# Order of the residual scaling and the first expert-row gathers on the GpSimd queue

A Trainium2 kernel in raw Bass, reviewed for correctness before it was run.

## The reference

~~~python
import jax
import jax.numpy as jnp
from jax import lax
import numpy as np
D_MODEL = 1024
BATCH = 1
SEQ = 256
DEPTH = 1
DEC_BATCH = 1
DEC_SEQ = 64
PAST_LEN = 512
CHUNK = 64
N_META = 16
N_HEADS = 8
N_KV = 2
Q_PER_KV = N_HEADS // N_KV
HEAD_DIM = 64
D_ATTN = N_HEADS * HEAD_DIM
D_KV = N_KV * HEAD_DIM
WINDOW = 128
WIN_CHUNKS = WINDOW // CHUNK
ROPE_DIM = HEAD_DIM // 4
ROPE_THETA = 500000.0
D_RNN = D_MODEL
N_RNN_BLOCKS = 8
RNN_BLOCK = D_RNN // N_RNN_BLOCKS
CONV_W = 4
LRU_C = 8.0
N_GROUPS = 4
EXPERTS_PER_GROUP = 4
N_EXPERTS = N_GROUPS * EXPERTS_PER_GROUP
TOP_K_INNER = 2
D_EXPERT = 512
ALPHA = (2 * DEPTH) ** 0.25
BETA = (8 * DEPTH) ** -0.25
LN_EPS = 1e-5
D_IN = D_ATTN + 2 * D_KV + 2 * D_RNN + 2 * D_MODEL
IN_SPLITS = (D_ATTN, D_ATTN + D_KV, D_ATTN + 2 * D_KV, D_ATTN + 2 * D_KV + D_RNN, D_ATTN + 2 * D_KV + 2 * D_RNN)
kernel_name = 'hybrid_swa_sink_rglru_hmoe_stream_step'
def layer_norm(x, g, b):
    xf = x.astype(jnp.float32)
    mu = jnp.mean(xf, axis=-1, keepdims=True)
    var = jnp.mean(jnp.square(xf - mu), axis=-1, keepdims=True)
    y = (xf - mu) * lax.rsqrt(var + LN_EPS) * g.astype(jnp.float32) + b.astype(jnp.float32)
    return y.astype(x.dtype)
def partial_rope(x, pos):
    half = ROPE_DIM // 2
    inv_freq = ROPE_THETA ** (-jnp.arange(half, dtype=jnp.float32) / half)
    ang = pos.astype(jnp.float32)[:, None] * inv_freq[None, :]
    cos = jnp.cos(ang)[:, None, :]
    sin = jnp.sin(ang)[:, None, :]
    xr = x[..., :ROPE_DIM].astype(jnp.float32)
    x1, x2 = xr[..., :half], xr[..., half:]
    rot = jnp.concatenate([x1 * cos - x2 * sin, x2 * cos + x1 * sin], axis=-1)
    return jnp.concatenate([rot.astype(x.dtype), x[..., ROPE_DIM:]], axis=-1)
def project_in(h, w_in, b_gate, pos):
    B, T, _ = h.shape
    z = h @ w_in
    q, k, v, xr, gr, gl = jnp.split(z, IN_SPLITS, axis=-1)
    q = partial_rope(q.reshape(B, T, N_HEADS, HEAD_DIM), pos)
    k = partial_rope(k.reshape(B, T, N_KV, HEAD_DIM), pos)
    v = v.reshape(B, T, N_KV, HEAD_DIM)
    return q, k, v, xr, gr, gl + b_gate
def sink_attention(q, k, v, mask, sinks):
    B, N, Q = q.shape[:3]
    qg = q.reshape(B, N, Q, N_KV, Q_PER_KV, HEAD_DIM)
    s = jnp.einsum('bnqkgd,bnlkd->bnkgql', qg, k, preferred_element_type=jnp.float32) * (HEAD_DIM ** -0.5)
    s = jnp.where(mask[None, :, None, None], s, -jnp.inf)
    sink = sinks.astype(jnp.float32).reshape(1, 1, N_KV, Q_PER_KV, 1, 1)
    m = jnp.maximum(jnp.max(s, axis=-1, keepdims=True), sink)
    p = jnp.exp(s - m)
    p = p / (jnp.sum(p, axis=-1, keepdims=True) + jnp.exp(sink - m))
    o = jnp.einsum('bnkgql,bnlkd->bnqkgd', p.astype(v.dtype), v)
    return o.reshape(B, N * Q, D_ATTN)
def prompt_attention(q, k, v, sinks):
    B, T = q.shape[:2]
    S = T - N_META
    NC = S // CHUNK
    band = (WIN_CHUNKS + 1) * CHUNK
    o_meta = sink_attention(q[:, None, :N_META], k[:, None, :N_META], v[:, None, :N_META],
                            jnp.ones((1, N_META, N_META), bool), sinks)
    qc = q[:, N_META:].reshape(B, NC, CHUNK, N_HEADS, HEAD_DIM)
    def band_rows(x):
        xc = x[:, N_META:].reshape(B, NC, CHUNK, N_KV, HEAD_DIM)
        xp = jnp.pad(xc, ((0, 0), (WIN_CHUNKS, 0), (0, 0), (0, 0), (0, 0)))
        rows = jnp.concatenate([xp[:, j:j + NC] for j in range(WIN_CHUNKS + 1)], axis=2)
        meta = jnp.broadcast_to(x[:, None, :N_META], (B, NC, N_META, N_KV, HEAD_DIM))
        return jnp.concatenate([meta, rows], axis=2)
    kb, vb = band_rows(k), band_rows(v)
    key_chunk = jnp.arange(NC)[:, None] - WIN_CHUNKS + jnp.arange(band)[None, :] // CHUNK
    mask = jnp.concatenate([jnp.ones((NC, N_META), bool), key_chunk >= 0], axis=1)
    mask = jnp.broadcast_to(mask[:, None, :], (NC, CHUNK, N_META + band))
    o_real = sink_attention(qc, kb, vb, mask, sinks)
    return jnp.concatenate([o_meta, o_real], axis=1)
def rglru_branch(xr, gr, conv_buf, h0, conv_w, conv_b, w_a, b_a, w_x, b_x, lam):
    B, T, _ = xr.shape
    xpad = jnp.concatenate([conv_buf.astype(xr.dtype), xr], axis=1)
    xc = sum(xpad[:, j:j + T] * conv_w[j] for j in range(CONV_W)) + conv_b
    new_buf = xpad[:, -(CONV_W - 1):]
    xb = xc.reshape(B, T, N_RNN_BLOCKS, RNN_BLOCK)
    r = jax.nn.sigmoid((jnp.einsum('btnc,nce->btne', xb, w_a).reshape(B, T, D_RNN) + b_a).astype(jnp.float32))
    i = jax.nn.sigmoid((jnp.einsum('btnc,nce->btne', xb, w_x).reshape(B, T, D_RNN) + b_x).astype(jnp.float32))
    log_a = -LRU_C * r * jax.nn.softplus(-lam.astype(jnp.float32))
    a = jnp.exp(log_a)
    u = jnp.sqrt(-jnp.expm1(2.0 * log_a)) * i * xc.astype(jnp.float32)
    def step(h, au):
        a_t, u_t = au
        h = a_t * h + u_t
        return h, h
    h_last, hs = lax.scan(step, h0.astype(jnp.float32), (jnp.swapaxes(a, 0, 1), jnp.swapaxes(u, 0, 1)))
    y = jnp.swapaxes(hs, 0, 1) * jax.nn.gelu(gr.astype(jnp.float32))
    return y.astype(xr.dtype), new_buf, h_last.astype(xr.dtype)
def merge_branches(attn, rnn, gl, w_pa, w_pr, w_o):
    g = jax.nn.sigmoid(gl)
    g_attn, g_rnn = g[..., :D_MODEL], g[..., D_MODEL:]
    return (g_attn * (attn @ w_pa) + g_rnn * (rnn @ w_pr)) @ w_o
def hier_moe(x, w_group, b_group, w_router, b_router, w_gate, w_up, w_down):
    shp = x.shape
    xt = x.reshape(-1, D_MODEL)
    n = xt.shape[0]
    rows = jnp.arange(n)
    g_logits = (xt @ w_group).astype(jnp.float32) + b_group.astype(jnp.float32)
    g_prob = jax.nn.softmax(g_logits, axis=-1)
    g_idx = jnp.argmax(g_logits, axis=-1)
    g_w = g_prob[rows, g_idx][:, None]
    e_logits = jnp.einsum('nd,dge->nge', xt, w_router).astype(jnp.float32) + b_router.astype(jnp.float32)
    e_sel = e_logits[rows, g_idx]
    top_v, top_i = lax.top_k(e_sel, TOP_K_INNER)
    top_w = jax.nn.softmax(top_v, axis=-1) * g_w
    e_idx = g_idx[:, None] * EXPERTS_PER_GROUP + top_i
    combine = jnp.sum(jax.nn.one_hot(e_idx, N_EXPERTS, dtype=jnp.float32) * top_w[..., None], axis=1)
    y = jnp.zeros((n, D_MODEL), jnp.float32)
    for e in range(N_EXPERTS):
        h = jax.nn.silu(xt @ w_gate[e]) * (xt @ w_up[e])
        y = y + combine[:, e:e + 1] * (h @ w_down[e]).astype(jnp.float32)
    return y.astype(x.dtype).reshape(shp)
def setup_inputs(seed: int = 0) -> dict:
    key = jax.random.key(seed)
    keys = jax.random.split(key, 40)
    def nrm(i, shape, scale):
        return scale * jax.random.normal(keys[i], shape, jnp.float32)
    win_rows = min(WINDOW, PAST_LEN)
    a0 = jax.random.uniform(keys[20], (DEPTH, D_RNN), jnp.float32, 0.9, 0.999)
    s0 = a0 ** (1.0 / LRU_C)
    return {
        'x_prompt': nrm(0, (BATCH, SEQ, D_MODEL), 1.0),
        'x_sample': nrm(1, (DEC_BATCH, DEC_SEQ, D_MODEL), 1.0),
        'cache_meta_k': nrm(2, (DEPTH, DEC_BATCH, N_META, N_KV, HEAD_DIM), 1.0),
        'cache_meta_v': nrm(3, (DEPTH, DEC_BATCH, N_META, N_KV, HEAD_DIM), 1.0),
        'cache_win_k': nrm(4, (DEPTH, DEC_BATCH, win_rows, N_KV, HEAD_DIM), 1.0),
        'cache_win_v': nrm(5, (DEPTH, DEC_BATCH, win_rows, N_KV, HEAD_DIM), 1.0),
        'state_conv': nrm(6, (DEPTH, DEC_BATCH, CONV_W - 1, D_RNN), 1.0),
        'state_h': nrm(7, (DEPTH, DEC_BATCH, D_RNN), 0.5),
        'meta_tokens': nrm(8, (N_META, D_MODEL), 1.0),
        'ln_in_g': 1.0 + nrm(9, (D_MODEL,), 0.02),
        'ln_in_b': nrm(10, (D_MODEL,), 0.02),
        'w_in': nrm(11, (DEPTH, D_MODEL, D_IN), D_MODEL ** -0.5),
        'b_gate': nrm(12, (DEPTH, 2 * D_MODEL), 0.02),
        'attn_sinks': nrm(13, (DEPTH, N_HEADS), 0.5),
        'conv_w': nrm(14, (DEPTH, CONV_W, D_RNN), CONV_W ** -0.5),
        'conv_b': nrm(15, (DEPTH, D_RNN), 0.02),
        'w_rg_a': nrm(16, (DEPTH, N_RNN_BLOCKS, RNN_BLOCK, RNN_BLOCK), RNN_BLOCK ** -0.5),
        'b_rg_a': nrm(17, (DEPTH, D_RNN), 0.02),
        'w_rg_x': nrm(18, (DEPTH, N_RNN_BLOCKS, RNN_BLOCK, RNN_BLOCK), RNN_BLOCK ** -0.5),
        'b_rg_x': nrm(19, (DEPTH, D_RNN), 0.02),
        'lru_lambda': jnp.log(s0) - jnp.log1p(-s0),
        'w_branch_attn': nrm(21, (DEPTH, D_ATTN, D_MODEL), BETA * D_ATTN ** -0.5),
        'w_branch_rnn': nrm(22, (DEPTH, D_RNN, D_MODEL), BETA * D_RNN ** -0.5),
        'w_out': nrm(23, (DEPTH, D_MODEL, D_MODEL), BETA * D_MODEL ** -0.5),
        'ln1_g': 1.0 + nrm(24, (DEPTH, D_MODEL), 0.02),
        'ln1_b': nrm(25, (DEPTH, D_MODEL), 0.02),
        'w_group': nrm(26, (DEPTH, D_MODEL, N_GROUPS), D_MODEL ** -0.5),
        'b_group': nrm(27, (DEPTH, N_GROUPS), 0.01),
        'w_router': nrm(28, (DEPTH, D_MODEL, N_GROUPS, EXPERTS_PER_GROUP), D_MODEL ** -0.5),
        'b_router': nrm(29, (DEPTH, N_GROUPS, EXPERTS_PER_GROUP), 0.01),
        'w_gate': nrm(30, (DEPTH, N_EXPERTS, D_MODEL, D_EXPERT), D_MODEL ** -0.5),
        'w_up': nrm(31, (DEPTH, N_EXPERTS, D_MODEL, D_EXPERT), D_MODEL ** -0.5),
        'w_down': nrm(32, (DEPTH, N_EXPERTS, D_EXPERT, D_MODEL), BETA * D_EXPERT ** -0.5),
        'ln2_g': 1.0 + nrm(33, (DEPTH, D_MODEL), 0.02),
        'ln2_b': nrm(34, (DEPTH, D_MODEL), 0.02),
    }
def reference(x_prompt, x_sample, cache_meta_k, cache_meta_v, cache_win_k, cache_win_v, state_conv, state_h,
              meta_tokens, ln_in_g, ln_in_b, w_in, b_gate, attn_sinks, conv_w, conv_b, w_rg_a, b_rg_a,
              w_rg_x, b_rg_x, lru_lambda, w_branch_attn, w_branch_rnn, w_out, ln1_g, ln1_b, w_group, b_group,
              w_router, b_router, w_gate, w_up, w_down, ln2_g, ln2_b):
    B, S, _ = x_prompt.shape
    DB, TS, _ = x_sample.shape
    T = N_META + S
    meta = jnp.broadcast_to(meta_tokens.astype(x_prompt.dtype)[None], (B, N_META, D_MODEL))
    z_p = layer_norm(jnp.concatenate([meta, x_prompt], axis=1), ln_in_g, ln_in_b)
    z_s = layer_norm(x_sample, ln_in_g, ln_in_b)
    pos_p = jnp.arange(T)
    pos_s = N_META + PAST_LEN + jnp.arange(TS)
    win_p = min(WINDOW, S)
    mk_p, mv_p, wk_p, wv_p, cv_p, hh_p = [], [], [], [], [], []
    nk_s, nv_s, cv_s, hh_s = [], [], [], []
    for l in range(DEPTH):
        q, k, v, xr, gr, gl = project_in(z_p, w_in[l], b_gate[l], pos_p)
        attn = prompt_attention(q, k, v, attn_sinks[l])
        rnn, conv_new, h_new = rglru_branch(
            xr, gr, jnp.zeros((B, CONV_W - 1, D_RNN), xr.dtype), jnp.zeros((B, D_RNN), jnp.float32),
            conv_w[l], conv_b[l], w_rg_a[l], b_rg_a[l], w_rg_x[l], b_rg_x[l], lru_lambda[l])
        mix = merge_branches(attn, rnn, gl, w_branch_attn[l], w_branch_rnn[l], w_out[l])
        z_p = layer_norm(ALPHA * z_p + mix, ln1_g[l], ln1_b[l])
        z_p = layer_norm(ALPHA * z_p + hier_moe(z_p, w_group[l], b_group[l], w_router[l], b_router[l],
                                                w_gate[l], w_up[l], w_down[l]), ln2_g[l], ln2_b[l])
        mk_p.append(k[:, :N_META])
        mv_p.append(v[:, :N_META])
        wk_p.append(k[:, T - win_p:])
        wv_p.append(v[:, T - win_p:])
        cv_p.append(conv_new)
        hh_p.append(h_new)
        q, k, v, xr, gr, gl = project_in(z_s, w_in[l], b_gate[l], pos_s)
        k_all = jnp.concatenate([cache_meta_k[l].astype(k.dtype), cache_win_k[l].astype(k.dtype), k], axis=1)
        v_all = jnp.concatenate([cache_meta_v[l].astype(v.dtype), cache_win_v[l].astype(v.dtype), v], axis=1)
        attn = sink_attention(q[:, None], k_all[:, None], v_all[:, None],
                              jnp.ones((1, TS, k_all.shape[1]), bool), attn_sinks[l])
        rnn, conv_new, h_new = rglru_branch(
            xr, gr, state_conv[l], state_h[l],
            conv_w[l], conv_b[l], w_rg_a[l], b_rg_a[l], w_rg_x[l], b_rg_x[l], lru_lambda[l])
        mix = merge_branches(attn, rnn, gl, w_branch_attn[l], w_branch_rnn[l], w_out[l])
        z_s = layer_norm(ALPHA * z_s + mix, ln1_g[l], ln1_b[l])
        z_s = layer_norm(ALPHA * z_s + hier_moe(z_s, w_group[l], b_group[l], w_router[l], b_router[l],
                                                w_gate[l], w_up[l], w_down[l]), ln2_g[l], ln2_b[l])
        nk_s.append(k)
        nv_s.append(v)
        cv_s.append(conv_new)
        hh_s.append(h_new.astype(state_h.dtype))
    y_prompt = z_p[:, N_META:]
    y_sample = z_s
    meta_k_p = jnp.stack(mk_p, axis=0)
    meta_v_p = jnp.stack(mv_p, axis=0)
    win_k_p = jnp.stack(wk_p, axis=0)
    win_v_p = jnp.stack(wv_p, axis=0)
    conv_p = jnp.stack(cv_p, axis=0)
    h_p = jnp.stack(hh_p, axis=0)
    new_k_s = jnp.stack(nk_s, axis=0)
    new_v_s = jnp.stack(nv_s, axis=0)
    conv_s = jnp.stack(cv_s, axis=0)
    h_s = jnp.stack(hh_s, axis=0)
    return (y_prompt, y_sample, meta_k_p, meta_v_p, win_k_p, win_v_p, conv_p, h_p, new_k_s, new_v_s, conv_s, h_s)
_drawn_inputs = setup_inputs
def setup_inputs(seed=0):
    import zlib
    import numpy as np
    out = dict(_drawn_inputs(seed))
    spreads = {}
    factors = {'cache_meta_k': 5.906,
     'cache_meta_v': 8.0,
     'cache_win_k': 4.802,
     'cache_win_v': 3.869,
     'b_gate': 8.0,
     'attn_sinks': 64.0,
     'b_rg_a': 8.0,
     'b_rg_x': 7.805,
     'b_group': 18.352,
     'b_router': 25.609,
     'ln2_g': 8.007,
     'ln2_b': 8.066}
    for name, (base, spread) in spreads.items():
        noise = np.random.default_rng([zlib.crc32(name.encode()), seed]).standard_normal(out[name].shape)
        drawn = base * np.exp(spread * noise) if base else spread * noise
        out[name] = jnp.asarray(drawn.astype(out[name].dtype))
    for name, factor in factors.items():
        out[name] = (out[name] * factor).astype(out[name].dtype)
    return out
~~~

## The kernel before

This version passed the check below.

Parts that the change does not touch are left out, as marked.

~~~python
from contextlib import ExitStack
import numpy as np
import concourse.bass as bass
from concourse import mybir
F32 = mybir.dt.float32
F32R = mybir.dt.float32r
I32 = mybir.dt.int32
ALU = mybir.AluOpType
ACT = mybir.ActivationFunctionType
AX_X = mybir.AxisListType.X
P = 128
D = 1024
KD = D // P
SEQ, DEC, META = 256, 64, 16
NTOK = SEQ + DEC
NALL = NTOK + META
CHUNK, WIN = 64, 128
NH, NKV, HD = 8, 2, 64
HPK = NH // NKV
ROT = HD // 4
HALF = ROT // 2
THETA = 500000.0
LRU_C = 8.0
PAST = 512
CONVW = 4
QKV = (NH + 2 * NKV) * HD
ALPHA = 2.0 ** 0.25
EPS = 1e-5
NG, EPG = 4, 4
NE = NG * EPG
FE = 512
KF = FE // P
TILE_ROWS = (128, 128, DEC + META)
OUT_ROWS = (128, 128, DEC)
TP = META + SEQ
GAP = CONVW - 1
TW = TP + GAP + DEC
XPAD = TW + GAP
FIRST, REST = 64, 32
CAP = FIRST + REST
LEVELS = NTOK // CAP
NOV = 2 * NTOK // (CAP + 1)
NITEM = NE + NOV
W_COUNT, W_REST, W_BEFORE, W_TOTAL = NOV, NOV + 1, NOV + 1 + NE, NOV + 1 + 2 * NE
NWORD = W_TOTAL + 1
UNIT = KD * 256
RING = 3
U_QKV, U_XR, U_RG, U_GR, U_MERGE, U_OUT = 0, 3, 7, 8, 12, 28
NUNIT = 32
SPLIT = [*range(U_RG), *range(U_GR, U_MERGE)] + [u for u in range(U_MERGE, U_OUT) if (u - U_MERGE) % 4 < 2]
SPLIT_AT = ((9, 0), (10, 1), (11, 3))
C_XR = QKV
C_GR = C_XR + D
C_GL = C_GR + D
# ... lines 55 to 62 left out
CC, NCONST = const_layout()
def constants():
# ... lines 65 to 68 left out
    put("ident", np.eye(P))
    put("before", (row[:, None] < row[None, :]).astype(np.float32))
    put("ones", 1.0)
    pos = np.zeros((P, 3), np.float32)
# ... lines 73 to 76 left out
    inv = np.float32(THETA) ** (-np.arange(HALF, dtype=np.float32) / np.float32(HALF))
    ang = pos[:, :, None] * inv.astype(np.float32)[None, None, :]
    put("cos", np.cos(ang).reshape(P, -1))
    put("sin", np.sin(ang).reshape(P, -1))
# ... lines 81 to 85 left out
    put("tie", [4, 3, 2, 1])
    valid = np.array([[float(p < OUT_ROWS[j]) for j in range(3)] for p in range(P)])
    put("valid", valid)
    put("token", valid * (row[:, None] + P * np.arange(3)[None, :]))
    put("eps", EPS)
    return c
VEC = {}
# ... lines 93 to 97 left out
NVEC = _at
class Ring:
# ... lines 100 to 113 left out
    def arrived(self, eng, name):
        full, _, n = self.sems(name)
        eng.wait_ge(full, n + 1)
        return self.bank(name)
    def emptied(self, eng, name):
        _, free, n = self.sems(name)
        eng.wait_ge(free, n + 1)
# ... lines 121 to 136 left out
CHUNKS = 5
# ... lines 138 to 150 left out
def pe_fills():
# ... lines 152 to 172 left out
    for kind, j in OUT_ORDER:
        if (kind, j) == ("z1T", 2):
            s.append("logits")
        s += [(kind, j, h) for h in range(2)]
    s += ["ranks", "index"]
    return m, s
OUT_ORDER = (("out", 0), ("out", 1), ("z1T", 0), ("out", 2), ("z1T", 1), ("z1T", 2))
GR_AFTER = [3, 1, 1, 1, 1, 1]
GELU_AT = [c for c in range(CHUNKS) if sum(GR_AFTER[:c]) < 4 <= sum(GR_AFTER[:c + 1])]
def build(nc, t, outs):
    (y_prompt, y_sample, meta_k, meta_v, win_k, win_v, conv_p, h_p, new_k, new_v, conv_s, h_s) = outs
    with ExitStack() as ctx:
        def sb(name, shape, dt=F32):
            return ctx.enter_context(nc.sbuf_tensor(name, shape, dt))
        def sem(name):
            return ctx.enter_context(nc.semaphore(name))
        EXP = KD * FE + KD * FE + KF * D
        HALF_Z = KD // 2 * (NALL + META)
        with ExitStack() as under:
            def lower(name, n, dt=F32R):
                return under.enter_context(nc.sbuf_tensor(name, [P, n], dt))
# ... lines 194 to 201 left out
        NWORK = 3 * D + KD * (NALL + META) + 2 * KD * NTOK + 4 * NTOK + 160
# ... lines 203 to 257 left out
        area = Area(work, 0, NWORK)
        rows = area.take(3, D)
        area.take(2 * HALF_Z)
        zh = z_high[:, :].rearrange("p (k n) -> p k n", n=NALL + META)
        rnnT = area.take(KD, NTOK)
        attnT = area.take(4, NTOK)
        merged = area.take(KD, NTOK)
        z1T = rnnT
        ea = Area(work, 3 * D, NWORK)
        xg = [ea.take(D) for _ in range(3)]
# ... lines 268 to 313 left out
        banks = [ctx.enter_context(nc.psum_tensor(f"bank{i}", [P, 512], F32)) for i in range(8)]
        names_m, names_s = pe_fills()
        M = Ring(banks[0:4], [sem(f"m_full{i}") for i in range(4)], [sem(f"m_free{i}") for i in range(4)], names_m)
        S = Ring(banks[4:8], [sem(f"s_full{i}") for i in range(4)], [sem(f"s_free{i}") for i in range(4)], names_s)
        TB, HB, TH, YB, BB = banks[0:2], banks[2:5], banks[5], banks[6], banks[7]
        z1_dram = nc.dram_tensor("z1_rows", [NTOK, D], F32, kind="Internal")
        y_dram = nc.dram_tensor("expert_rows", [NITEM * CAP, D], F32, kind="Internal")
# ... lines 321 to 349 left out
        tail_out = sem("tail_out")
        z1_out = sem("z1_out")
        lg_exp_in, lg_exp = sem("lg_exp_in"), sem("lg_exp")
        chosen = sem("chosen")
# ... lines 354 to 356 left out
        ctrl_done = sem("ctrl_done")
        rows_scaled2 = sem("rows_scaled2")
        g_in = [sem(f"gate_in{i}") for i in range(3)]
        u_in = [sem(f"up_in{i}") for i in range(3)]
# ... lines 361 to 412 left out
        def _(sp):
            w_in = t["w_in"][0].rearrange("(k p) n -> p k n", p=P)
            w_pa, w_pr, w_o = t["w_branch_attn"][0], t["w_branch_rnn"][0], t["w_out"][0]
            xp, xs = t["x_prompt"][0], t["x_sample"][0]
            sp.dma_start(rows[:, 0, :], xp[0:P, :]).then_inc(x_in[0], 16)
            sp.dma_start(const[:], t["const"]).then_inc(const_in, 16)
            sp.dma_start(rows[:, 1, :], xp[P:2 * P, :]).then_inc(x_in[1], 16)
            sp.dma_start(rows[0:DEC, 2, :], xs).then_inc(x_in[2], 16)
            sp.dma_start(rows[DEC:DEC + META, 2, :], t["meta_tokens"]).then_inc(x_in[2], 16)
            def unit(u):
                if u == NUNIT - 1:
# ... lines 424 to 452 left out
                src = (t["w_gate"][0, e:e + 1], t["w_up"][0, e:e + 1]) if isinstance(e, int) else \
                    (t["w_gate"][0, bass.ds(e, 1)], t["w_up"][0, bass.ds(e, 1)])
                sp.dma_start(w_gate[s], src[0].rearrange("o (k p) f -> p (o k) f", p=P)).then_inc(g_in[s], 16)
                sp.dma_start(w_up[s], src[1].rearrange("o (k p) f -> p (o k) f", p=P)).then_inc(u_in[s], 16)
            def load_down(e, s):
                src = t["w_down"][0, e:e + 1] if isinstance(e, int) else t["w_down"][0, bass.ds(e, 1)]
                sp.dma_start(w_down[s], src.rearrange("o (k p) f -> p (o k) f", p=P)).then_inc(d_in[s], 16)
            def expert(e, s):
                load_hidden(e, s)
                load_down(e, s)
            def expert_part(e, part):
                dst = (w_gate, w_up, w_down)[part][e]
                src = (t["w_gate"], t["w_up"], t["w_down"])[part][0, e].rearrange("(k p) f -> p k f", p=P)
                sp.dma_start(dst, src).then_inc((g_in, u_in, d_in)[part][e], 16)
            EARLY = U_MERGE + 6
            for u in range(EARLY):
                unit(u)
            sp.wait_ge(rnn_made, 2)
            M.emptied(sp, ("PV", CHUNKS - 1))
            sp.wait_ge(tail_staged, 1)
            sp.wait_ge(kv_out, 16 * 6)
            for u in range(EARLY, NUNIT):
                unit(u)
                part, odd = divmod(u - EARLY, 2)
                if not odd and part < 5:
                    expert_part(*divmod(part, 3))
                if u == U_OUT + 1:
                    expert_part(1, 2)
            for u in range(U_OUT, NUNIT):
                unit_consumed(sp, u)
            expert(2, 2)
            with sp.Fori(1, NE // 3) as n:
                for s in range(3):
                    i = 3 * n + s
                    sp.wait_ge(hta_full, i - 2)
                    load_hidden(i, s)
                    sp.wait_ge(ya_full, i - 2)
                    load_down(i, s)
            sp.wait_ge(hta_full, NE - 3)
            load_hidden(NE - 1, 0)
            sp.wait_ge(ya_full, NE - 3)
            load_down(NE - 1, 0)
            sp.wait_ge(ctrl_done, 1)
            count = sp.value_load(ctrl_i[0:1, W_COUNT:W_COUNT + 1], min_val=0, max_val=NOV)
            with sp.If(count > 0):
                with sp.Fori(0, count) as v:
                    sp.wait_ge(ya_full, v + NE)
                    e = sp.value_load(ctrl_i[0:1, bass.ds(v, 1)], min_val=0, max_val=NE - 1)
                    expert(e, 1)
            for j, dst in enumerate((y_prompt[0, 0:P, :], y_prompt[0, P:SEQ, :], y_sample[0])):
                sp.wait_ge(rows_ready, 7 + j)
                sp.dma_start(dst, rows[0:OUT_ROWS[j], j, :]).then_inc(out_done, 16)
            sp.wait_ge(out_done, 48)
            sp.wait_ge(kv_out, 96)
            sp.wait_ge(tail_out, 64)
        @block.gpsimd
        def _(pool):
            for name, key, spec in (("conv_w", "conv_w", "j (c p) -> (j c) p"), ("state_conv", "state_conv", "j (c p) -> (j c) p")):
                a, b = VEC[name]
                src = t[key][0] if name == "conv_w" else t[key][0, 0]
                pool.dma_start(vrow[a:b, :], src.rearrange(spec, p=P)).then_inc(vec_in, 16)
            for name, key in (("conv_b", "conv_b"), ("b_a", "b_rg_a"), ("b_x", "b_rg_x"), ("lam", "lru_lambda"),
                              ("b_gate", "b_gate")):
                a, b = VEC[name]
                pool.dma_start(vrow[a:b, :], t[key][0].rearrange("(c p) -> c p", p=P)).then_inc(vec_in, 16)
            a, b = VEC["state_h"]
            pool.dma_start(vrow[a:b, :], t["state_h"][0, 0].rearrange("(c p) -> c p", p=P)).then_inc(vec_in, 16)
            for h in range(2):
                src = t["attn_sinks"][0].rearrange("(c h) -> h c", h=2)[h:h + 1, :].to_broadcast([HD, 4])
                pool.dma_start(sink[HD * h:HD * h + HD, :], src, allow_slow_non_contiguous=True).then_inc(sink_in, 16)
            flat = "r h d -> r (h d)"
            pool.dma_start(kW, t["cache_win_k"][0, 0].rearrange(flat)).then_inc(cache_in, 16)
            pool.dma_start(vW, t["cache_win_v"][0, 0].rearrange(flat)).then_inc(cache_in, 16)
            pool.dma_start(kS[DEC:DEC + META, :], t["cache_meta_k"][0, 0].rearrange(flat)).then_inc(cache_in, 16)
            pool.dma_start(vS[DEC:DEC + META, :], t["cache_meta_v"][0, 0].rearrange(flat)).then_inc(cache_in, 16)
            low_of(pool, SPLIT[0], nc.gpsimd)
            nc.gpsimd.memset(merged[:, 0:4, :].rearrange("p k n -> p (k n)")[:, 0:D], 0.0).then_inc(zeroed, 1)
            pool.wait_ge(zeroed, 1)
            zeros = merged[0:REST, 0:4, :].rearrange("p k n -> p (k n)")[:, 0:D]
            for i in range(NE):
                pool.dma_start(y_dram[CAP * i + FIRST:CAP * (i + 1), :], zeros).then_inc(zero_out, 16)
            zeros = merged[0:CAP, 0:4, :].rearrange("p k n -> p (k n)")[:, 0:D]
            for i in range(NE, NITEM - 1):
                pool.dma_start(y_dram[CAP * i:CAP * (i + 1), :], zeros).then_inc(zero_out, 16)
            for j in range(3):
                for h in range(2):
                    S.emptied(pool, ("zT", j, h))
            for j in range(3):
                n = TILE_ROWS[j]
                nc.gpsimd.tensor_scalar(rows[0:n, j, :], rows[0:n, j, :], ALPHA, None, ALU.mult).then_inc(scaled, 1)
            M.emptied(pool, ("qkv", 2, 2))
            pool.dma_start(vM[0:META, :], qkv[DEC:DEC + META, 2, QKV - P:QKV]).then_inc(vm_in, 16)
            pool.wait_ge(roped, 1)
            nc.gpsimd.tensor_copy(kS[0:DEC, :], qkv[0:DEC, 2, NH * HD:NH * HD + P]).then_inc(side_keys, 1)
            nc.gpsimd.tensor_copy(vS[0:DEC, :], qkv[0:DEC, 2, QKV - P:QKV]).then_inc(side_keys, 1)
            pool.wait_ge(roped, 3)
            for ko, vo, j, lo, n in ((meta_k, meta_v, 2, DEC, META), (win_k, win_v, 1, 0, P), (new_k, new_v, 2, 0, DEC)):
                pool.dma_start(ko[0, 0].rearrange(flat), qkv[lo:lo + n, j, NH * HD:NH * HD + P]).then_inc(kv_out, 16)
                pool.dma_start(vo[0, 0].rearrange(flat), qkv[lo:lo + n, j, QKV - P:QKV]).then_inc(kv_out, 16)
            pool.dma_start(wr[:, :, 0:NG], t["w_group"][0].rearrange("(k p) g -> p k g", p=P),
                           allow_slow_non_contiguous=True).then_inc(router_in, 16)
            pool.dma_start(wr[:, :, NG:20], t["w_router"][0].rearrange("(k p) g e -> p k (g e)", p=P),
                           allow_slow_non_contiguous=True).then_inc(router_in, 16)
            pool.dma_start(br[:, 0:NG], t["b_group"]).then_inc(router_in, 16)
            pool.dma_start(br[:, NG:20], t["b_router"].rearrange("a g e -> a (g e)")).then_inc(router_in, 16)
            S.emptied(pool, "tail")
            pool.dma_start(conv_p[0, 0].rearrange("j (c p) -> (j c) p", p=P), stage_rows[0:24, :]).then_inc(tail_out, 16)
            pool.dma_start(conv_s[0, 0].rearrange("j (c p) -> (j c) p", p=P), stage_rows[24:48, :]).then_inc(tail_out, 16)
            pool.dma_start(h_p[0, 0].rearrange("(c p) -> c p", p=P), stage_rows[48:56, :]).then_inc(tail_out, 16)
            pool.dma_start(h_s[0, 0].rearrange("(c p) -> c p", p=P), stage_rows[56:64, :]).then_inc(tail_out, 16)
            for j in range(3):
                for h in range(2):
                    S.emptied(pool, ("z1T", j, h))
            pool.wait_ge(z1_out, 48)
            for j in range(3):
                n = OUT_ROWS[j]
                nc.gpsimd.tensor_scalar(rows[0:n, j, :], rows[0:n, j, :], ALPHA, None, ALU.mult).then_inc(rows_scaled2, 1)
            def gather(i, s):
                nc.gpsimd.indirect_dma_start(
                    out=xg[s][0:CAP, :], out_offset=None, in_=z1_dram[:, :],
                    in_offset=bass.IndirectOffsetOnAxis(ap=index_i[0:CAP, i:i + 1], axis=0)).then_inc(xg_in[s], 16)
            pool.wait_ge(route_done, 1)
            for i in range(NE):
                if i >= 3:
                    pool.wait_ge(xt_full, i - 2)
                gather(i, i % 3)
            pool.wait_ge(ctrl_done, 1)
            count = pool.value_load(ctrl_i[0:1, W_COUNT:W_COUNT + 1], min_val=0, max_val=NOV)
            for v in range(NOV):
                with pool.If(count > v):
                    pool.wait_ge(xt_full, NE + v)
                    gather(NE + v, 1)
            pool.wait_ge(y_written, 1)
            for j in range(3):
                for k in range(2):
                    nc.gpsimd.indirect_dma_start(
                        out=yg[j][k][0:OUT_ROWS[j], :], out_offset=None, in_=y_dram[:, :],
                        in_offset=bass.IndirectOffsetOnAxis(ap=slot_i[0:OUT_ROWS[j], k, j:j + 1], axis=0))\
                        .then_inc(yg_in[j], 16)
        @block.tensor
        def _(pe):
            pe.wait_ge(const_in, 16)
            def transpose_rows(kind, j, n):
                for h in range(2):
                    b = S.claim(pe, (kind, j, h))
                    for k in range(4):
                        kk = 4 * h + k
                        mm = nc.tensor.transpose(b[:, k * P:k * P + n], rows[0:n, j, kk * P:kk * P + P], ident[0:n, 0:n])
                    mm.then_inc(S.f_full((kind, j, h)), 1)
            def parts(u):
                return [w.rearrange("p (k n) -> p k n", n=256) for w in (high[split_order(u) % 2], low[u % RING])]
            for j in range(3):
                n = TILE_ROWS[j]
                pe.wait_ge(rows_ready, j + 1)
                transpose_rows("zT", j, n)
            for u in range(3):
                pe.wait_ge(low_made, split_order(u) + 1)
                for j in range(3):
                    n = TILE_ROWS[j]
                    at = META + P * j
                    if u == 0:
                        for h in range(2):
                            S.emptied(pe, ("zT", j, h))
                    b = M.claim(pe, ("qkv", j, u))
                    wh, wl = parts(u)
                    for k in range(KD):
                        z = slice(at, at + n)
                        nc.tensor.matmul(b[0:n, 0:256], zh[:, k, z], wh[:, k, :], start=(k == 0), stop=False)
                        nc.tensor.matmul(b[0:n, 0:256], zh[:, k, z], wl[:, k, :], start=False, stop=False)
                        mm = nc.tensor.matmul(b[0:n, 0:256], zl[k // 4][:, k % 4, z], wh[:, k, :], start=False, stop=(k == KD - 1))
                    mm.then_inc(M.f_full(("qkv", j, u)), 1)
            pe.wait_ge(vec_in, 128)
            b = S.claim(pe, "vec")
            nc.tensor.transpose(b[:, 0:NVEC], vrow[0:NVEC, :], ident[0:NVEC, 0:NVEC]).then_inc(S.f_full("vec"), 1)
            def chan_split(u, c, name, lo):
                pe.wait_ge(low_made, split_order(u) + 1)
                wh, wl = parts(u)
                b = M.claim(pe, name)
                o = slice((c % 2) * P, (c % 2) * P + P)
                for k in range(KD):
                    nc.tensor.matmul(b[:, 0:NALL - lo], wh[:, k, o], zh[:, k, lo:NALL], start=(k == 0), stop=False)
                    nc.tensor.matmul(b[:, 0:NALL - lo], wh[:, k, o], zl[k // 4][:, k % 4, lo:NALL], start=False, stop=False)
                    mm = nc.tensor.matmul(b[:, 0:NALL - lo], wl[:, k, o], zh[:, k, lo:NALL], start=False, stop=(k == KD - 1))
                mm.then_inc(M.f_full(name), 1)
            def chan(u, c, name, rhs, kk):
                unit_loaded(pe, u)
                w = ring[u % RING].rearrange("p (k n) -> p k n", n=256)
                b = M.claim(pe, name)
                o = (c % 2) * P
                n = rhs(0).shape[-1]
                for k in range(kk):
                    mm = nc.tensor.matmul(b[:, 0:n], w[:, k, o:o + P], rhs(k), start=(k == 0), stop=(k == kk - 1))
                mm.then_inc(M.f_full(name), 1)
            for c in range(KD):
                chan_split(U_XR + c // 2, c, ("xr", c), 0)
            pe.wait_ge(roped, 3)
            for j in range(3):
                n = OUT_ROWS[j]
                b = M.claim(pe, ("QT", j))
                for c in range(4):
                    mm = nc.tensor.transpose(b[:, c * P:c * P + n], qkv[0:n, j, c * P:c * P + P], ident[0:n, 0:n])
                mm.then_inc(M.f_full(("QT", j)), 1)
            b = M.claim(pe, "KT")
            for j in range(3):
                n = TILE_ROWS[j]
                mm = nc.tensor.transpose(b[:, P * j:P * j + n], qkv[0:n, j, NH * HD:NH * HD + P], ident[0:n, 0:n])
            mm.then_inc(M.f_full("KT"), 1)
            pe.wait_ge(side_keys, 2)
            pe.wait_ge(cache_in, 64)
            b = M.claim(pe, "KS")
            nc.tensor.transpose(b[:, 0:P], kW, ident)
            nc.tensor.transpose(b[:, P:P + DEC + META], kS[0:DEC + META, :], ident[0:DEC + META, 0:DEC + META])\
                .then_inc(M.f_full("KS"), 1)
            unit_loaded(pe, U_RG)
            wrg = ring[U_RG % RING].rearrange("p (w n e) -> p w n e", w=2, e=P)
            for c in range(KD):
                pe.wait_ge(conv_made, c + 1)
                for w, kind in enumerate("ri"):
                    b = M.claim(pe, (kind, c))
                    nc.tensor.matmul(b[:, 0:TW], wrg[:, w, c, :], xc[:, c, :], start=True, stop=True)\
                        .then_inc(M.f_full((kind, c)), 1)
            def scores(c):
                for g in range(4):
                    kv, half = divmod(g, 2)
                    hp = slice(HD * kv, HD * kv + HD)
                    b = S.claim(pe, ("S", c, g))
                    q = qT[hp, c, P * half:P * half + P]
                    if c < 4:
                        lo, hi, _ = chunk_keys(c)
                        nc.tensor.matmul(b[:, 0:hi - lo], q, kT[hp, lo:hi], start=True, stop=True)
                        mm = nc.tensor.matmul(b[:, hi - lo:hi - lo + META], q, kT[hp, NTOK:NALL], start=True, stop=True)
                    else:
                        mm = nc.tensor.matmul(b[:, 0:WIN + DEC + META], q, kTs[hp, :], start=True, stop=True)
                    mm.then_inc(S.f_full(("S", c, g)), 1)
            def turn_probs(c):
                blocks = chunk_blocks(c)
                pe.wait_ge(prob_ready, c + 1)
# ... lines 690 to 694 left out
            def attend(c):
                blocks = chunk_blocks(c)
                b = M.claim(pe, ("PV", c))
                for i in range(len(blocks)):
                    M.emptied(pe, ("PT", c, i))
                if c == 0:
                    pe.wait_ge(vm_in, 16)
# ... lines 702 to 715 left out
            for name in (("QT", 0), ("QT", 1), ("QT", 2), "KT", "KS"):
                M.emptied(pe, name)
            gr = iter(range(KD))
            for c in range(CHUNKS + 1):
# ... lines 720 to 731 left out
            for p in range(0, KD, 2):
# ... lines 733 to 738 left out
                if p == 0:
                    M.emptied(pe, ("PV", CHUNKS - 1))
                for m in (p, p + 1):
                    chan(u + 2, m, ("pa", m), lambda k: attnT[:, k, :], 4)
# ... lines 743 to 750 left out
            def logits(j):
                n = OUT_ROWS[j]
                b = S.bank("logits")
                for h in range(2):
                    S.emptied(pe, ("z1T", j, h))
                for k in range(KD):
                    nc.tensor.matmul(b[0:n, 20 * j:20 * j + 20], z1T[:, k, P * j:P * j + n], wr[:, k, :],
                                     start=(k == 0), stop=False)
                return nc.tensor.matmul(b[0:n, 20 * j:20 * j + 20], ones[0:1, 0:n], br[:, :], start=False, stop=True)
            for kind, j in OUT_ORDER:
                n = OUT_ROWS[j]
                if (kind, j) == ("z1T", 2):
                    pe.wait_ge(router_in, 64)
                    S.claim(pe, "logits")
                    logits(0)
                    logits(1)
                if kind == "z1T":
                    pe.wait_ge(rows_ready, 3 + j + 1)
                    transpose_rows("z1T", j, n)
                    continue
                for h in range(2):
# ... lines 772 to 873 left out
        def _(act):
# ... lines 875 to 925 left out
            for j in range(3):
                n = OUT_ROWS[j]
                b = M.arrived(act, ("QT", j)).rearrange("p (c x q) -> p x c q", c=4, q=CHUNK)
                for x in range(n // CHUNK):
# ... lines 930 to 959 left out
            def gelu_input(cc):
                b = M.arrived(act, ("gr", cc))
                nc.scalar.copy(rnnT[:, cc, :], b[:, 0:NTOK]).then_inc(M.f_free(("gr", cc)), 1)
                if cc % 4 == 3:
                    M.emptied(act, ("gr", cc))
                    if cc > 3:
                        act.wait_ge(gelu_done, 1)
# ... lines 967 to 1006 left out
            def turned(j):
                act.wait_ge(rows_ready, 3 + j + 1)
                n = OUT_ROWS[j]
                act.dma_start(z1_dram[P * j:P * j + n, :], rows[0:n, j, :]).then_inc(z1_out, 16)
                for h in range(2):
                    b = S.arrived(act, ("z1T", j, h)).rearrange("p (k n) -> p k n", n=P)
                    nc.scalar.copy(z1T[:, 4 * h:4 * h + 4, P * j:P * j + n], b[:, :, 0:n])\
                        .then_inc(S.f_free(("z1T", j, h)), 1)
            deviation(1, 0, P)
            deviation(1, 1, P)
# ... lines 1017 to 1080 left out
            for j in range(3):
                deviation(2, j, OUT_ROWS[j])
        @block.vector
        def _(dve):
            step = Steps(dve, dve_step)
            V = nc.vector
# ... lines 1087 to 1090 left out
            def moments(j, n):
                for h in range(2):
                    step(V.bn_stats(stats[0:n, j, 6 * h:6 * h + 6], rows[0:n, j, 512 * h:512 * h + 512]))
                step.settle()
                V.bn_aggr(mv[0:n, j, :], stats[0:n, j, :]).then_inc(var_ready, 1)
            def normed(i, j, n):
                if j == 0:
                    dve.wait_ge(norm_in, 32 * (i + 1))
                dve.wait_ge(var_ready, 3 * i + j + 1)
                step(stt(rows[0:n, j, :], rows[0:n, j, :], mv[0:n, j, 0:1], gb[0:n, 0, :], ALU.subtract, ALU.mult))
                dve.wait_ge(std_ready, 3 * i + j + 1)
                alone(V.reciprocal(rstd[0:n, j:j + 1], rstd[0:n, j:j + 1]))
                stt(rows[0:n, j, :], rows[0:n, j, :], rstd[0:n, j:j + 1], gb[0:n, 1, :], ALU.mult, ALU.add)\
                    .then_inc(rows_ready, 1)
            def token_low(j):
# ... lines 1106 to 1128 left out
            V.tensor_copy(vcol, b[:, 0:NVEC]).then_inc(S.f_free("vec"), 1)
            S.emptied(dve, "vec")
            alone(ts(sp_t[1], vc("lam", 0, KD), -1.0, None, ALU.mult))
            tt(sp_t[0], sp_t[1], vc("lam", 0, KD), ALU.max).then_inc(lam_ready, 1)
            step(ts(hba, vc("b_a", 0, KD), 0.5, None, ALU.mult))
            step(ts(hbx, vc("b_x", 0, KD), 0.5, None, ALU.mult))
            step(ts(hbg, vc("b_gate", 0, 2 * KD), 0.5, None, ALU.mult))
            step(V.memset(xpad[:, :, 0:GAP], 0.0))
            states = vc("state_conv", 0, GAP * KD).rearrange("p (j c) -> p c j", c=KD)
# ... lines 1138 to 1140 left out
            for i, j in enumerate((2, 0, 1)):
                n = TILE_ROWS[j]
                for u in range(3):
                    M.emptied(dve, ("qkv", j, u))
                heads = qkv[0:n, j, 0:(NH + NKV) * HD].rearrange("p (h d) -> p h d", d=HD)
                x1, x2 = heads[:, :, 0:HALF], heads[:, :, HALF:ROT]
# ... lines 1147 to 1156 left out
            dve.wait_ge(lam_exp, 1)
            alone(ts(sp_t[2], sp_t[1], 2.0, None, ALU.add))
            alone(V.reciprocal(sp_t[2], sp_t[2]))
            alone(tt(sp_t[2], sp_t[2], sp_t[1], ALU.mult))
            alone(tt(sp_t[3], sp_t[2], sp_t[2], ALU.mult))
            alone(ts(sp_t[4], sp_t[3], 1.0 / 17, None, ALU.mult))
            for k in (15, 13, 11, 9, 7, 5, 3):
                alone(stt(sp_t[4], sp_t[4], 1.0 / k, sp_t[3], ALU.add, ALU.mult))
            alone(stt(sp_t[4], sp_t[4], 1.0, sp_t[2], ALU.add, ALU.mult))
            alone(ts(sp_t[5], vc("lam", 0, KD), -1.0, 0.0, ALU.mult, ALU.max))
            alone(stt(sp_t[5], sp_t[4], 2.0, sp_t[5], ALU.mult, ALU.add))
            alone(ts(sp4, sp_t[5], 0.5 * LRU_C, None, ALU.mult))
            ts(nsp4, sp_t[5], -0.5 * LRU_C, None, ALU.mult).then_inc(cols_ready, 1)
            for c in range(0, KD, 2):
                if c == 2:
                    low_of(dve, SPLIT[6])
                for q in (c, c + 1):
                    M.emptied(dve, ("xr", q))
                    step(ts(xc[:, q, :], xpad[:, q, 0:TW], vc("conv_w", q), vc("conv_b", q), ALU.mult, ALU.add))
                for j in range(1, CONVW):
# ... lines 1177 to 1185 left out
            for c in range(0, KD, 2):
                for q in (c, c + 1):
                    M.emptied(dve, ("i", q))
                two = slice(c, c + 2)
                alone(tt(asq[:, :, :], dec[:, two, :], dec[:, two, :], ALU.mult))
# ... lines 1191 to 1193 left out
            def softmax_max(c):
# ... lines 1195 to 1203 left out
                alone(stt(m_c[:, k, :], mx[:, k, :], HD ** -0.5, sink, ALU.mult, ALU.max))
                alone(ts(nm[:, k, :], m_c[:, k, :], -1.0, None, ALU.mult))
                tt(m_c[:, k, :], sink, m_c[:, k, :], ALU.subtract).then_inc(max_ready, 1)
            def softmax_norm(c):
                k = c % 2
                dve.wait_ge(exp_made, c + 1)
                for g in range(4):
                    S.emptied(dve, ("S", c, g))
                alone(tt(dn[:, k, :], rs[:, k, :], es[:, k, :], ALU.add))
                alone(V.reciprocal(rd[:, k, :], dn[:, k, :]))
                n = sum(w for _, w in chunk_blocks(c))
                for g in range(4):
                    inst = ts(prob[k][:, g, 0:n], prob[k][:, g, 0:n], rd[:, k, g:g + 1], None, ALU.mult)
                inst.then_inc(prob_ready, 1)
            def recurrence(c):
# ... lines 1219 to 1228 left out
            def gelu_cubes(h):
                dve.wait_ge(gelu_sq, h + 1)
                M.emptied(dve, ("gr", 4 * h + 3))
                stt(gel, gel, 1.0, rnnT[:, 4 * h:4 * h + 4, :], ALU.add, ALU.mult).then_inc(gelu_cube, 1)
            def branch(h):
# ... lines 1234 to 1268 left out
            for p in range(0, KD, 2):
                for w, (gate, proj) in enumerate((("ga", "pa"), ("gr_gate", "pr"))):
                    for m in (p, p + 1):
                        M.emptied(dve, (gate, m))
                        b = M.arrived(dve, (proj, m))
                        stt(mtmp[m % 2][w], mtmp[m % 2][w], 1.0, b[:, 0:NTOK], ALU.add, ALU.mult)\
# ... lines 1275 to 1277 left out
                for m in (p, p + 1):
                    for proj in ("pa", "pr"):
                        M.emptied(dve, (proj, m))
                    tt(merged[:, m, :], mtmp[m % 2][0], mtmp[m % 2][1], ALU.add).then_inc(merge_made, 1)
            b = S.arrived(dve, "tail")
            V.tensor_copy(stage_rows[0:64, :], b[0:64, 0:P]).then_inc(S.f_free("tail"), 1)
            dve.wait_ge(scaled, 3)
            for j in range(3):
                n = OUT_ROWS[j]
                for h in range(2):
                    half = rows[0:n, j, 512 * h:512 * h + 512]
                    b = S.arrived(dve, ("out", j, h))
                    stt(half, b[0:n, :], 0.5, half, ALU.mult, ALU.add).then_inc(S.f_free(("out", j, h)), 1)
                    S.emptied(dve, ("out", j, h))
                moments(j, n)
                normed(1, j, n)
# ... lines 1294 to 1305 left out
            step.settle()
            S.emptied(dve, "logits")
            glog, elog = logit[:, :, 0:NG], logit[:, :, NG:20].rearrange("p j (g e) -> p j g e", e=EPG)
            first_max(glog, g_top, g_hot)
# ... lines 1310 to 1329 left out
            step(V.tensor_reduce(g_top, exo[:, 0:12].rearrange("p (j g) -> p j g", g=NG), AX_X, ALU.add))
            step(ts(tie_top, exo[:, 12:15], 1.0, None, ALU.add))
            step.settle()
            alone(tt(g_top, g_top, tie_top, ALU.mult))
# ... lines 1334 to 1338 left out
            step.settle()
            S.emptied(dve, "ranks")
            for m in range(1, LEVELS + 1):
                if m == 1:
                    step(ts(ov, count_e, float(CAP), None, ALU.is_gt))
                    step(ts(level, rank, float(CAP), None, ALU.is_ge))
                else:
                    step(stt(ov, count_e, float(CAP * m), ov, ALU.is_gt, ALU.add))
                    step(stt(level, rank, float(CAP * m), level, ALU.is_ge, ALU.add))
                step.settle()
            step(V.tensor_tensor_scan(ov_end, ones[:, 0:NE], ov, 0.0, ALU.mult, ALU.add))
            step(ts(past, level, 1.0, None, ALU.min))
            step(stt(spot[:, 1], level, -float(CAP), rank, ALU.mult, ALU.add))
            step.settle()
# ... lines 1353 to 1376 left out
            alone(V.tensor_reduce(ov_exp, ov_cmp, AX_X, ALU.add))
            alone(ts(ov_exp, ov_exp, float(NE - 1), None, ALU.min))
            step(V.tensor_copy(ctrl_i[:, 0:NOV], ov_exp))
            step(V.tensor_copy(ctrl_i[:, W_COUNT:W_REST], ov_end[:, NE - 1:NE]))
            alone(ts(ov, count_e, float(FIRST), None, ALU.is_gt))
            alone(V.tensor_tensor_scan(ov_end, ones[:, 0:NE], ov, 0.0, ALU.mult, ALU.add))
            step(V.tensor_copy(ctrl_i[:, W_REST:W_BEFORE], ov))
# ... lines 1384 to 1426 left out
            with dve.If(count > 0):
                with dve.Fori(0, count) as v:
# ... lines 1429 to 1431 left out
                    hidden_columns(v + NE)
            dve.wait_ge(rows_scaled2, 3)
            for j in range(4):
                if j < 3:
                    n = OUT_ROWS[j]
                    dve.wait_ge(yg_in[j], 32)
                    for k in range(2):
                        alone(stt(rows[0:n, j, :], yg[j][k][0:n, :], weight[k][0:n, j:j + 1], rows[0:n, j, :], ALU.mult, ALU.add))
                    moments(j, n)
                if j > 0:
                    normed(2, j - 1, OUT_ROWS[j - 1])
INPUTS = ["x_prompt", "x_sample", "cache_meta_k", "cache_meta_v", "cache_win_k", "cache_win_v", "state_conv", "state_h",
          "meta_tokens", "ln_in_g", "ln_in_b", "w_in", "b_gate", "attn_sinks", "conv_w", "conv_b", "w_rg_a", "b_rg_a",
          "w_rg_x", "b_rg_x", "lru_lambda", "w_branch_attn", "w_branch_rnn", "w_out", "ln1_g", "ln1_b", "w_group",
          "b_group", "w_router", "b_router", "w_gate", "w_up", "w_down", "ln2_g", "ln2_b"]
OUTPUTS = [(1, SEQ, D), (1, DEC, D), (1, 1, META, NKV, HD), (1, 1, META, NKV, HD), (1, 1, WIN, NKV, HD),
           (1, 1, WIN, NKV, HD), (1, 1, GAP, D), (1, 1, D), (1, 1, DEC, NKV, HD), (1, 1, DEC, NKV, HD),
           (1, 1, GAP, D), (1, 1, D)]
def kernel(**inputs):
# ... lines 1451 to 1457 left out
    for key, a in arrays.items():
        aps[key[3:]] = nc.dram_tensor(key, a.shape, F32, kind="ExternalInput").ap()
    outs = [nc.dram_tensor(f"out_{i}", shape, F32, kind="ExternalOutput").ap() for i, shape in enumerate(OUTPUTS)]
# ... lines 1461 to 1464 left out
~~~

## The change

The change takes the ALPHA scaling of the post-attention rows off the path between routing and the expert gathers. The scaling block becomes `scale_residual()`, called once the first three gathers have been issued, so the three `xg` slots start filling as soon as `route_done` fires. The scaled rows are needed only at the end, by the final combine on VectorE, so the scaling can overlap with the first experts' transposes and matmuls.

~~~diff
--- before.py
+++ after.py
@@ -559,15 +559,16 @@
             pool.dma_start(conv_p[0, 0].rearrange("j (c p) -> (j c) p", p=P), stage_rows[0:24, :]).then_inc(tail_out, 16)
             pool.dma_start(conv_s[0, 0].rearrange("j (c p) -> (j c) p", p=P), stage_rows[24:48, :]).then_inc(tail_out, 16)
             pool.dma_start(h_p[0, 0].rearrange("(c p) -> c p", p=P), stage_rows[48:56, :]).then_inc(tail_out, 16)
             pool.dma_start(h_s[0, 0].rearrange("(c p) -> c p", p=P), stage_rows[56:64, :]).then_inc(tail_out, 16)
-            for j in range(3):
-                for h in range(2):
-                    S.emptied(pool, ("z1T", j, h))
-            pool.wait_ge(z1_out, 48)
-            for j in range(3):
-                n = OUT_ROWS[j]
-                nc.gpsimd.tensor_scalar(rows[0:n, j, :], rows[0:n, j, :], ALPHA, None, ALU.mult).then_inc(rows_scaled2, 1)
+            def scale_residual():
+                for j in range(3):
+                    for h in range(2):
+                        S.emptied(pool, ("z1T", j, h))
+                pool.wait_ge(z1_out, 48)
+                for j in range(3):
+                    n = OUT_ROWS[j]
+                    nc.gpsimd.tensor_scalar(rows[0:n, j, :], rows[0:n, j, :], ALPHA, None, ALU.mult).then_inc(rows_scaled2, 1)
             def gather(i, s):
                 nc.gpsimd.indirect_dma_start(
                     out=xg[s][0:CAP, :], out_offset=None, in_=z1_dram[:, :],
                     in_offset=bass.IndirectOffsetOnAxis(ap=index_i[0:CAP, i:i + 1], axis=0)).then_inc(xg_in[s], 16)
@@ -575,8 +576,10 @@
             for i in range(NE):
                 if i >= 3:
                     pool.wait_ge(xt_full, i - 2)
                 gather(i, i % 3)
+                if i == 2:
+                    scale_residual()
             pool.wait_ge(ctrl_done, 1)
             count = pool.value_load(ctrl_i[0:1, W_COUNT:W_COUNT + 1], min_val=0, max_val=NOV)
             for v in range(NOV):
                 with pool.If(count > v):
~~~

## The check

The check is the build for the chip, then a run in the instruction-level simulator with its race detector on. The run must end, and the outputs must be finite and agree with the reference within bounds. The ways it can end:

A. it passes
B. a data race: two accesses to the same memory (SBUF, PSUM or DRAM) that nothing orders, a PSUM bank conflict among them
C. a semaphore race: a wait that different increments can meet, or an increment or clear that is not ordered with a wait and can change what the wait sees
D. deadlock or hang: instructions wait on each other for ever, whether the build finds the cycle, the simulator stops, or the run times out
E. NaN or inf turns up in an output or on the way
F. wrong values: finite, but they differ from the reference by more than the check allows
G. a read of memory that was never written or still holds another tile's data, or an access out of bounds
H. the build refuses the kernel: no space, an operand or instruction that the hardware rules do not allow, or a check of the builder such as low-precision accumulation
I. the chip stops the program with an error

## The review, before the run

The change only reorders the GpSimd stream. Three groups of waits move from before the gathers to after gather 2: the six `S.emptied(pool, ("z1T", j, h))`, `pool.wait_ge(z1_out, 48)`, and the three scalings. Each wait may have protected more than the scaling, so each is checked against the gathers that now precede it.

**`rows`.** ACT's DMA to `z1_dram` and PE's z1T transposes read it, and the scaling then overwrites it. Both waits moved together with the scaling, so the overwrite is still ordered. VectorE uses the scaled rows after `dve.wait_ge(rows_scaled2, 3)`. The function runs exactly once, at `i == 2`, and gives three increments. Safe.

**`xg` slots against earlier tenants.**
- `xg` covers words 3D to 3D+3072 of `work`.
- `area.take(2 * HALF_Z)` is 2·4·352 = 2816 words, so `rnnT`, which is also `z1T`, starts at 3D+2816. `xg[2]` overlaps the first 256 words of `z1T`.
- ACT's copies into `z1T` release banks that PE awaits in `logits(j)`. VectorE consumes the logits before it can compute ranks and indices, and routing ends in `route_done`.
- Gather 2 is therefore still behind both the writers and the readers of `z1T`, without the moved `S.emptied` waits. The older high-part data there was read by still earlier PE work. Safe.

**`index_i`.** `pool.wait_ge(route_done, 1)` still precedes every gather. Safe.

**Slot reuse and deadlock.**
- Gathers 0 to 2 fill slots 0 to 2. Gather 3 waits for `xt_full` ≥ 1, and so on, as before.
- `scale_residual()` waits only on z1T bank releases and on DMAs that ACT issued before routing. Neither depends on later GpSimd work, so there is no cycle.
- The bank-release semaphores only rise, so waiting later is harmless.

**`z1_dram`.** This is the doubtful place.
- Writers: ACT, in `turned(j)`, `act.dma_start(z1_dram[P * j:P * j + n, :], ...).then_inc(z1_out, 16)`. That is three DMAs, 48 in total.
- Readers: the gathers, with `in_=z1_dram[:, :]` and row indices that can name any of the 320 tokens.
- In the old order `pool.wait_ge(z1_out, 48)` did two jobs. It kept the scaling off `rows` while they were being read, and it made every gather follow the landing of all z1 rows.
- In the new order gathers 0, 1 and 2 are issued after `route_done` only. Gathers 3 to 15 and the overflow gathers still follow the wait.

Does `route_done` imply that `z1_out` reached 48? Its chain is rows_ready → PE transposes → ACT copies into `z1T` → logits → VectorE routing. It passes through ACT's instruction stream after the `dma_start`, but that shows only that the DMA was issued. The Trainium skill's page "DMA: Bandwidth & Descriptors" says nothing but the completion semaphore tells that a DMA's data has landed, and that issuing order or a shared queue does not order a dependent DMA. Here even the queues differ: ACT writes and GpSimd reads.

No other visible line waits on `z1_out`. Nothing else needs to, since the scaling is the next writer of `rows` and the gathers are the readers of `z1_dram`. An omitted line of ACT or VectorE could wait on it before routing ends, but no purpose for one is apparent.

In simulated time the last z1 DMA probably lands during the long chain of small routing instructions, so the values would likely be right. The race detector goes by ordering, so it should report the DRAM write of `z1_dram` against the read by one of the first three gathers.

**Numerics, shapes, PSUM.** The scaling arithmetic, operand shapes and bank use are the same. No new instruction form appears, so the build should accept it.

The place that deserves the least trust is `gather(i, i % 3)` for i = 0, 1, 2, ahead of the `z1_out` wait.

Chances: A 9%, B 84%, C 2%, D 1%, E 1%, F 1%, G 2%, H 0%, I 0%.

Forecast: B.

## The result

The version failed with a data race.

~~~text
RaceCondition: Single-core race (core 0)
READ(z1_rows) without proper synchronization with prior op WRITE(z1_rows) that updates z1_out to 16, but this READ only waited on z1_out >= 0. Both are SDMA packets (numbered per (queue, engine) ring, over the whole run, in the order their producers registered them): prior is packets on HWDGE queue of Activation (qActDynamicHW) engines 0,1,2,3,4,5,6,7,8,9,10,11,12,13,14,15 (#5 on engine 0); current is packet #50 on SWDGE queue 0 (qPoolDynamic) engine 0: different DMA queues, and nothing but a waited semaphore orders packets across queues. Remedy: wait the earlier DMA's semaphore before issuing [cut]
Prior Instruction I-3929 : ACT DMACopy wait:S[rows_ready]>=4 out=[dt.float32@z1_rows_set:[[1024, 128], [1, 1024]]] in=[dt.float32@work_set:[[12448, 128], [1, 1024]]] queue=qActDynamicHW mode=Copy oob_is_err=True cce_op=AluOpType.bypass single_packet=False ant_dge_precooked=True  update:S[z1_out]+=16
Current Instruction I-317 :  PL DMACopy out=[dt.float32@work_set+3072:[[12448, 96], [1, 1024]]] in=[dt.float32@z1_rows_set:[[1024, 320], [1, 1024]], dt.int32@index_i_set:[[22, 96], [1, 1]], R[Pool_last_index_315]] queue=qPoolDynamic mode=Copy oob_is_err=True cce_op=AluOpType.bypass single_packet=False ant_dge_precooked=False  update:S[xg_in0]+=16
~~~

## The repair

A later version passed the same check. Against the failing version:

~~~diff
--- before.py
+++ after.py
@@ -558,27 +558,27 @@
             S.emptied(pool, "tail")
             pool.dma_start(conv_p[0, 0].rearrange("j (c p) -> (j c) p", p=P), stage_rows[0:24, :]).then_inc(tail_out, 16)
             pool.dma_start(conv_s[0, 0].rearrange("j (c p) -> (j c) p", p=P), stage_rows[24:48, :]).then_inc(tail_out, 16)
             pool.dma_start(h_p[0, 0].rearrange("(c p) -> c p", p=P), stage_rows[48:56, :]).then_inc(tail_out, 16)
             pool.dma_start(h_s[0, 0].rearrange("(c p) -> c p", p=P), stage_rows[56:64, :]).then_inc(tail_out, 16)
             def scale_residual():
                 for j in range(3):
                     for h in range(2):
                         S.emptied(pool, ("z1T", j, h))
-                pool.wait_ge(z1_out, 48)
                 for j in range(3):
                     n = OUT_ROWS[j]
                     nc.gpsimd.tensor_scalar(rows[0:n, j, :], rows[0:n, j, :], ALPHA, None, ALU.mult).then_inc(rows_scaled2, 1)
             def gather(i, s):
                 nc.gpsimd.indirect_dma_start(
                     out=xg[s][0:CAP, :], out_offset=None, in_=z1_dram[:, :],
                     in_offset=bass.IndirectOffsetOnAxis(ap=index_i[0:CAP, i:i + 1], axis=0)).then_inc(xg_in[s], 16)
             pool.wait_ge(route_done, 1)
+            pool.wait_ge(z1_out, 48)
             for i in range(NE):
                 if i >= 3:
                     pool.wait_ge(xt_full, i - 2)
                 gather(i, i % 3)
                 if i == 2:
                     scale_residual()
             pool.wait_ge(ctrl_done, 1)
             count = pool.value_load(ctrl_i[0:1, W_COUNT:W_COUNT + 1], min_val=0, max_val=NOV)
             for v in range(NOV):
~~~

## Which parts matter

Each of these was run through the same check:

- only the part of the repair at lines 567 to 567 (from `pool.wait_ge(z1_out, 48)`) of the failing version: failed with a data race, as before
- only the part of the repair at lines 576 to 576 (from `for i in range(NE):`) of the failing version: passed the check

## Why

The change moved `pool.wait_ge(z1_out, 48)` behind three instructions that needed it. In the passing version the GpSimd stream ran this wait, then the scaling, then `pool.wait_ge(route_done, 1)`, then all the gathers. In the failing version the wait sits inside `scale_residual()`, called under `if i == 2:` after `gather(i, i % 3)`. Gathers 0, 1 and 2 are therefore issued with no wait on `z1_out` before them.

The wait had two jobs. It kept the in-place scaling of `rows` off the DMAs that were still reading `rows`. It also ordered the writes of `z1_dram` before the gathers that read `z1_dram`. The first job moved together with its user. The second lost its place for the first three gathers.

The message names this pair. The prior instruction is an ACT DMACopy that waits for `rows_ready` ≥ 4. In `turned(j)` the wait is `3 + j + 1`, so this is j = 0, the copy of the first 128 rows, which brings `z1_out` to 16. The current instruction is a GpSimd DMACopy that writes `work_set+3072`. That is 3·1024, the start of `xg[0]`, and it updates `xg_in0`.

Slot 0 serves gathers 0, 3, 6, 9, 12 and 15 of the static loop, and the overflow gathers use slot 1. Gathers 3 onward follow the wait in the same stream. The report says that this read only waited on `z1_out >= 0`, so it is gather 0. Its source pattern spans all 320 rows of `z1_rows`, of which its indices may name any, and the report shows that this read overlaps the write.

`pool.wait_ge(route_done, 1)` does not fill the gap. Routing depends on z1 through PE transposes of `rows` and ACT copies into `z1T`, not through `z1_dram`. It can show that ACT issued the DMA, but not that the data landed. The two DMAs also use different queues, qActDynamicHW and qPoolDynamic, and the tool says that only a waited semaphore orders packets across queues.

The repair has two parts, and the runs separate them:
- Adding `pool.wait_ge(z1_out, 48)` after `pool.wait_ge(route_done, 1)` and before the loop passed on its own. This is the cure.
- Removing the wait from `scale_residual()` alone failed with a data race, as before. It contributes nothing to the cure. It is harmless beside the added line, because the scaling comes later in the same GpSimd stream and so is still behind the wait.

This is a real cure, not a silencing. Three DMAs add 16 each, so 48 is reached only when all three have fully landed. Waiting for all of them is right, because a gather's indices may name a row of any of the three blocks. The scaling still runs after gather 2, so the intended reordering survives.

The report names one pair, so it does not show gathers 1 and 2. By the code they had the same gap. The evidence does not say whether any value would have been wrong in that run, nor what the repaired order gains in time.

## On a chip

It can do harm on a chip: a gather that overtakes the landing of a z1 row would read old DRAM contents and feed a wrong row to an expert, with no error raised. This rests on the Trainium skill's page "DMA: Bandwidth & Descriptors", which says that only the full completion semaphore shows that a DMA's data has landed. The routing work in between may often hide the fault, and no chip run is shown.

## The review in hindsight

The review was right in both letter and place. The deciding step was to ask what else the moved wait protected: "In the old order `pool.wait_ge(z1_out, 48)` did two jobs." It then tested whether `route_done` could stand in for the lost ordering. It followed the routing chain through ACT's stream and found that the chain "shows only that the DMA was issued".

It also counted which gathers lost the wait: 0, 1 and 2, with gathers 3 to 15 still covered. The report's `xg_in0` and `z1_out >= 0` agree with that count. Keeping the likely values apart from the ordering led it to B and not to F. It left open that a line not visible might wait on `z1_out`; the tool's report shows that no such wait ordered the reported pair.

## What to carry to other kernels

When a block that contains a wait is moved later, list every later instruction on that engine that relied on the wait, not only those inside the block. A wait placed to protect a buffer's source may also be the only thing that orders a DRAM write before its readers. A semaphore showing that later computation has finished does not by itself show that a DMA issued along the way has landed. Wait for the DMA's own full count (the sum, where several DMAs share the semaphore) before issuing a DMA on any queue, the same one included, that reads its bytes.
